# A change to a kernel

A Trainium2 kernel in Tile. Each change is traced through the code before it is run; then its result is given, and at the end why.

## The inputs

From the reference program:

~~~python
D_MODEL = 1024
BATCH = 1
SEQ = 256
DEPTH = 2
RET_HEADS = 4
RET_DK = 64
RET_DV = 128
RET_CHUNK = 128
ROPE_BASE = 10000.0
POOL_GROUPS = 4
POOL_DIM = 128
POOL_WINDOWS = (2, 4, 8, 16)
GDN_HEADS = 4
GDN_DK = 128
GDN_DV = 128
GDN_CONV = 4
GDN_CHUNK = 64
BRANCH_W = 512
N_BRANCH = 3
MOE_GROUPS = 4
MOE_EXPERTS_PER_GROUP = 4
MOE_TOP_K = 2
MOE_HIDDEN = 512
N_EXPERTS = MOE_GROUPS * MOE_EXPERTS_PER_GROUP
DEEPNORM_ALPHA = (2 * DEPTH) ** 0.25
DEEPNORM_BETA = (8 * DEPTH) ** -0.25
LN_EPS = 1e-5
RMS_EPS = 1e-6
IN_SIZES = (RET_HEADS * RET_DK, RET_HEADS * RET_DK, RET_HEADS * RET_DV, RET_HEADS * RET_DV,
            POOL_GROUPS * POOL_DIM,
            GDN_HEADS * GDN_DK, GDN_HEADS * GDN_DK, GDN_HEADS * GDN_DV, GDN_HEADS * GDN_DV,
            GDN_HEADS, GDN_HEADS,
            N_BRANCH * D_MODEL)
IN_COLS = sum(IN_SIZES)
kernel_name = "hybrid_retention_pool_gdn_hiermoe_deepnorm"
~~~

The reference program's inputs, by name, type and shape:

~~~text
x: float32 [1, 256, 1024]
w_in: float32 [2, 1024, 7176]
pool_w: float32 [2, 4, 128, 128]
pool_scale: float32 [2, 512]
conv_w: float32 [2, 4, 1536]
A_log: float32 [2, 4]
dt_bias: float32 [2, 4]
gdn_norm_w: float32 [2, 128]
w_branch: float32 [2, 3, 512, 1024]
w_out: float32 [2, 1024, 1024]
ln1_g: float32 [2, 1024]
ln1_b: float32 [2, 1024]
router_coarse_w: float32 [2, 1024, 4]
router_coarse_b: float32 [2, 4]
router_fine_w: float32 [2, 1024, 16]
router_fine_b: float32 [2, 16]
w_gate: float32 [2, 16, 1024, 512]
w_up: float32 [2, 16, 1024, 512]
w_down: float32 [2, 16, 512, 1024]
ln2_g: float32 [2, 1024]
ln2_b: float32 [2, 1024]
~~~

## The kernel

This version passes the check below. Parts that the changes do not touch are left out, as marked.

~~~python
import math
from contextlib import ExitStack
import numpy as np
import concourse.bass as bass
import concourse.tile as tile
from concourse import mybir
from concourse._compat import with_exitstack
F32 = mybir.dt.float32
F32R = mybir.dt.float32r
I32 = mybir.dt.int32
AF = mybir.ActivationFunctionType
ALU = mybir.AluOpType
AX = mybir.AxisListType
ET = mybir.EngineType
PSUM = bass.MemoryType.PSUM
P = 128
T = 256
D = 1024
DEPTH = 2
ALPHA = (2 * DEPTH) ** 0.25
LN_EPS = 1e-5
RMS_EPS = 1e-6
WINDOWS = (2, 4, 8, 16)
SLOTS = 32
NE = 16
PRE = 3
BIG = 1e30
COL = {"rqk": 0, "rv": 512, "rg": 1024, "pu": 1536, "gq": 2048, "gk": 2560, "gv": 3072, "gz": 3584,
       "ba": 4096, "gate": 4104}
GROUPS = (0, 2, 1, 3)
CONST = {}
CONST_W = 0
for _n, _w in (("ident", P), ("sel32", 32), ("sel4", 4), ("tri", P), ("ones", P), ("iota", P), ("rank", 4),
               ("rankg", 4), ("mhalf", 16)):
    CONST[_n] = (CONST_W, _w)
    CONST_W += _w
FIRST_W = CONST["tri"][0]
# ... lines 38 to 45 left out
def make_consts():
    c = np.zeros((P, CONST_W), np.float32)
    def put(name, a):
        o, w = CONST[name]
        c[:, o:o + w] = np.asarray(a, np.float64).reshape(P, w)
    j = np.arange(P)[:, None]
    i = np.arange(P)[None, :]
    causal = (j <= i) & (j // 64 == i // 64)
    put("ident", np.eye(P))
    put("lt", causal)
    put("maskd", np.where(causal, 0.0, -BIG))
    put("mlev", np.stack([(i // (2 * b) == j // (2 * b)) & ((i // b) % 2 == 1) & ((j // b) % 2 == 0)
                          for b in (1, 2, 4, 8, 16, 32)], 1))
    put("tri", j < i)
    put("ones", np.ones((P, P)))
    put("iota", np.broadcast_to(np.arange(P), (P, P)))
    t = np.arange(256)[None, :]
    band = []
    for w in WINDOWS:
        cnt = np.minimum(t + 1, w)
        band.append(((t - j >= 0) & (t - j < w)) / cnt - (t == j))
    band2 = [((i - j >= 0) & (i - j < w)) / w - (i == j) for w in WINDOWS]
    put("band", np.concatenate([np.concatenate(band, 1), np.concatenate(band2, 1)], 1))
    lg = np.log(1.0 - np.exp2(-5.0 - np.arange(4)))
    put("decay", np.stack([np.where(t >= j, np.exp(np.maximum(t - j, 0) * lg[h]), 0.0) for h in range(4)], 1) * 0.125)
    freq = (np.float32(10000.0) ** (-np.arange(32, dtype=np.float32) / np.float32(32))).astype(np.float32)
    ang = (np.arange(T, dtype=np.float32)[:, None] * freq[None, :]).astype(np.float32).astype(np.float64)
    ang = ang.reshape(2, P, 32).transpose(1, 0, 2)
    put("cos", np.cos(ang))
    put("sin", np.sin(ang))
    put("rank", np.broadcast_to(np.array([4.0, 3.0, 2.0, 1.0]), (P, 4)))
    put("rankg", np.broadcast_to(4.0 - np.array(GROUPS), (P, 4)))
    put("mhalf", np.full((P, 16), -0.5))
    put("sel32", j % 32 == np.arange(32)[None, :])
    put("sel4", j == 32 * np.arange(4)[None, :])
    return c
@with_exitstack
def trunk(ctx: ExitStack, tc: tile.TileContext, x, w_in, pool_w, pool_scale, conv_w, A_log, dt_bias, gdn_norm_w,
          w_branch, w_out, ln1_g, ln1_b, rc_w, rc_b, rf_w, rf_b, w_gate, w_up, w_down, ln2_g, ln2_b, consts, out,
          dbg=None):
    nc = tc.nc
    dbg = dbg or {}
    cpool = ctx.enter_context(tc.tile_pool(name="cpool", bufs=1))
    pool = ctx.enter_context(tc.tile_pool(name="pool", bufs=1))
    pa = ctx.enter_context(tc.tile_pool(name="pa", bufs=4, space=PSUM))
    pt = ctx.enter_context(tc.tile_pool(name="pt", bufs=4, space=PSUM))
    uid = [0]
    def mk(shape, tag, dt=F32, bufs=1, pool_=None):
        uid[0] += 1
        return (pool_ or pool).tile(shape, dt, tag=tag, name=f"{tag}_{uid[0]}", bufs=bufs)
    def ps_a():
        return mk([P, 512], "a", bufs=4, pool_=pa)
    def ps_t():
        return mk([P, 512], "t", bufs=4, pool_=pt)
    def ps4():
        return ps_t().rearrange("p (h i) -> p h i", h=4)
    def ps2():
        return ps_t().rearrange("p (h i) -> p h i", h=2)
    def page(tag, dt=F32, bufs=1, n=1024):
        return mk([P, n], tag, dt, bufs)
    def h4(t):
        return t.rearrange("p (h i) -> p h i", h=4)
    def bh4(t):
        return t.rearrange("p (b h i) -> p b h i", b=2, h=4)
    def dump(name, ap):
        if name in dbg:
            nc.gpsimd.dma_start(dbg[name], ap)
    def small(tag, shape, dt=F32, bufs=1):
        return mk(shape, "s_" + tag, dt, bufs)
    xt = cpool.tile([P, 2, D], F32, name="xt")
    cst = cpool.tile([P, DENSE_0], F32, name="cst")
    for b in range(2):
        nc.sync.dma_start(xt[:, b, :], x[0, b * P:(b + 1) * P, :])
        if b == 0:
            nc.sync.dma_start(cst[:, 0:FIRST_W], consts[:, 0:FIRST_W])
    R = [mk([P, 2048], f"R{i}") for i in range(5)]
    Mb = [mk([P, 2048], f"M{i}") for i in range(10)]
    def C(name):
        o, w = CONST[name]
        if o < DENSE_0:
            return cst[:, o:o + w]
        if o < DENSE_1:
            return Mb[8][:, o - DENSE_0:o - DENSE_0 + w]
        return Mb[9][:, o - DENSE_1:o - DENSE_1 + w]
    ident, lt, maskd, tri, ones = C("ident"), C("lt"), C("maskd"), C("tri"), C("ones")
    sel32, sel4 = C("sel32"), C("sel4")
    mlev = C("mlev").rearrange("p (l i) -> p l i", l=6)
    iota = C("iota")
    band0 = C("band")[:, 0:1024].rearrange("p (g t) -> p g t", g=4)
    band1 = C("band")[:, 1024:1536].rearrange("p (g t) -> p g t", g=4)
    decay = C("decay").rearrange("p (h t) -> p h t", h=4)
    cosb = C("cos").rearrange("p (b f) -> p b f", b=2)
    sinb = C("sin").rearrange("p (b f) -> p b f", b=2)
    chan = cpool.tile([P, 104], F32, name="chan")
    def load_prep():
        nc.sync.dma_start(cst[:, FIRST_W:], consts[:, FIRST_W:DENSE_0])
        prep = page("zs", bufs=2, n=512)
        nc.sync.dma_start(prep[0:96, 0:P], conv_w.rearrange("l i (c p) -> (l i c) p", p=P))
        nc.sync.dma_start(prep[96:104, 0:P], pool_scale.rearrange("l (g p) -> (l g) p", p=P))
        pch = ps_t()
        nc.tensor.transpose(pch[:, 0:104], prep[0:104, 0:P], ident[0:104, 0:104])
        nc.vector.tensor_copy(chan, pch[:, 0:104])
    ring = list(R)
    def unit(src, cond=None):
        r = ring.pop(0)
        ring.append(r)
        view = r.rearrange("p (a b) -> p a b", a=src.shape[1])
        if cond is None:
            nc.sync.dma_start(view, src)
        else:
            nc.sync.dma_start(view, src, cond=cond)
        return view
    def rows(ap2):
        return ap2.rearrange("(p k) c -> p k c", p=P)
    def kp(ap2):
        return ap2.rearrange("(k p) c -> p k c", p=P)
    def rstd_of(src_var, n, eps, tag):
        ve = small(tag + "v", [P, n])
        nc.vector.tensor_scalar_add(ve, src_var, eps)
        r = small(tag, [P, n])
        nc.gpsimd.tensor_tensor(r, ve, C("mhalf")[:, 0:n], op=ALU.pow)
        return r
    def layer_norm(b, halves, g_bc, b_bc):
        st = small("lnst", [P, 2, 6], bufs=2)
        mv = small("lnmv", [P, 2], bufs=2)
        for c in range(2):
            nc.vector.bn_stats(st[:, c, :], halves[c])
        nc.vector.bn_aggr(mv, st)
        r = rstd_of(mv[:, 1:2], 1, LN_EPS, "lnr")
        for c in range(2):
            s = slice(512 * c, 512 * c + 512)
            nc.vector.scalar_tensor_tensor(xt[:, b, s], halves[c], mv[:, 0:1], g_bc[:, s], op0=ALU.subtract, op1=ALU.mult)
        for c in range(2):
            s = slice(512 * c, 512 * c + 512)
            nc.vector.scalar_tensor_tensor(xt[:, b, s], xt[:, b, s], r, b_bc[:, s], op0=ALU.mult, op1=ALU.add)
    def bcast(t, src, n):
        nc.gpsimd.dma_start(t[:, 0:n], src.to_broadcast([P, n]))
        return t[:, 0:n]
    def transpose_rows(src, b, evac):
        s = src.rearrange("p (c k) -> p k c", k=8)
        for q in range(2):
            p = ps4()
            for j in range(4):
                nc.tensor.transpose(p[:, j, :], s[:, 4 * q + j, :], ident)
            evac(p, slice(4 * q, 4 * q + 4), slice(b * P, (b + 1) * P))
    def split_evac(hi, lo):
        def f(p, ks, ts_):
            nc.scalar.copy(hi[:, ks, ts_], p)
            nc.vector.tensor_sub(lo[:, ks, ts_], p, hi[:, ks, ts_])
        return f
    def split_w(src):
        wh = mk([P, 1024], "wh", F32R, 3)
        wl = mk([P, 1024], "wl", F32R, 2)
        nc.scalar.copy(wh, src)
        nc.vector.tensor_sub(wl, src, wh)
        return wh, wl
    def mm3(acc, hi, lo, wh, wl, first, last):
        nc.tensor.matmul(acc, hi, wh, start=first, stop=False)
        nc.tensor.matmul(acc, lo, wh, start=False, stop=False)
        nc.tensor.matmul(acc, hi, wl, start=False, stop=last)
    def mh(t):
        return t[:, None, :].to_broadcast([P, 4, P])
    def flat(v):
        return v.rearrange("p a b -> p (a b)")
    tbs = [slice(0, P), slice(P, T)]
    for l in range(DEPTH):
        xh = mk([P, 8, T], "xh", F32R)
        xl = mk([P, 8, T], "xl", F32R)
        for b in range(2):
            transpose_rows(xt[:, b, :], b, split_evac(xh, xl))
        def proj(c0):
            acc = [ps_a(), ps_a()]
            for hf in range(2):
                u = unit(rows(w_in[l])[:, 4 * hf:4 * hf + 4, c0:c0 + 512])
                for q in range(2):
                    wh, wl = split_w(flat(u[:, 2 * q:2 * q + 2, :]))
                    for kk in range(2):
                        k = 4 * hf + 2 * q + kk
                        s = slice(kk * 512, kk * 512 + 512)
                        for b in range(2):
                            mm3(acc[b], xh[:, k, tbs[b]], xl[:, k, tbs[b]], wh[:, s], wl[:, s], k == 0, k == 7)
            return acc
# ... lines 228 to 245 left out
                    def w(i):
                        c = l * 48 + i * 12 + ci * 4 + h
                        return chan[:, c:c + 1]
# ... lines 249 to 254 left out
        K = gdn_conv("gk", 1, h4(Mb[0][:, 0:1024]))
        Q = gdn_conv("gq", 0, h4(Mb[0][:, 1024:2048]))
        V = gdn_conv("gv", 2, h4(Mb[5][:, 0:1024]))
        def sm(tag, shape=None):
            return small(tag, shape or [P, 2, 4])
        wba = sm("wsm", [P, 8, 32])
# ... lines 261 to 276 left out
        def bc2(t):
            return t[:, None, :].to_broadcast([P, 2, 4])
# ... lines 279 to 308 left out
        for hh in range(2):
# ... lines 310 to 322 left out
        U, E = bh4(Mb[1][:, 0:1024]), bh4(Mb[1][:, 1024:2048])
# ... lines 324 to 404 left out
        WT = bh4(Mb[0][:, 0:1024])
        UU = U
# ... lines 407 to 416 left out
        GO = bh4(Mb[5][:, 0:1024])
# ... lines 418 to 458 left out
        def new_y():
            return mk([P, 4, T], "yh", F32R), mk([P, 4, T], "yl", F32R)
# ... lines 461 to 487 left out
        def transpose_y(src, b, yh, yl):
            p = ps4()
            for h in range(4):
                nc.tensor.transpose(p[:, h, :], src[:, h, :], ident)
            nc.scalar.copy(yh[:, :, tbs[b]], p)
            nc.vector.tensor_sub(yl[:, :, tbs[b]], p, yh[:, :, tbs[b]])
        acc = proj(COL["rqk"])
# ... lines 495 to 497 left out
        acc = proj(COL["rv"])
# ... lines 499 to 518 left out
        for hh in range(2):
# ... lines 520 to 540 left out
        acc = proj(COL["rg"])
# ... lines 542 to 550 left out
        acc = proj(COL["pu"])
# ... lines 552 to 582 left out
        acc = proj(COL["gz"])
        nwb = bcast(sm("row", [P, P]), gdn_norm_w[l:l + 1, :], P)
        nwz = Dm
        for b in range(2):
            nc.scalar.activation(nwz[:, b], h4(acc[b]), AF.Silu)
            nc.gpsimd.tensor_mul(nwz[:, b], nwz[:, b], mh(nwb))
            for h in range(4):
                nc.vector.scalar_tensor_tensor(GO[:, b, h, :], GO[:, b, h, :], orr[:, b, h:h + 1], nwz[:, b, h, :],
                                               op0=ALU.mult, op1=ALU.mult)
        yh, yl = new_y()
        for b in range(2):
            transpose_y(GO[:, b], b, yh, yl)
        lift(2, yh, yl)
        for b in range(2):
            dump(f"mixed{l}_{b}", mixed[b])
        mxh = mk([P, 8, T], "xh", F32R)
        mxl = mk([P, 8, T], "xl", F32R)
        for b in range(2):
            transpose_rows(mixed[b], b, split_evac(mxh, mxl))
        lng = bcast(page("tok", bufs=2), ln1_g[l:l + 1, :], D)
        lnb = bcast(page("tok", bufs=2), ln1_b[l:l + 1, :], D)
        acc = [[ps_a(), ps_a()], [ps_a(), ps_a()]]
        for u4 in range(4):
            u = unit(rows(w_out[l])[:, 2 * u4:2 * u4 + 2, :])
            ws = [split_w(u[:, kk, :]) for kk in range(2)]
            order = [(kk, b) for kk in range(2) for b in range(2)] if u4 < 3 else [(kk, b) for b in range(2) for kk in range(2)]
            for kk, b in order:
                k = 2 * u4 + kk
                wh, wl = ws[kk]
                for half in range(2):
                    s = slice(half * 512, half * 512 + 512)
                    mm3(acc[b][half], mxh[:, k, tbs[b]], mxl[:, k, tbs[b]], wh[:, s], wl[:, s], k == 0, k == 7)
        for b in range(2):
            for half in range(2):
                s = slice(half * 512, half * 512 + 512)
                nc.vector.scalar_tensor_tensor(xt[:, b, s], xt[:, b, s], ALPHA, acc[b][half], op0=ALU.mult, op1=ALU.add)
            layer_norm(b, [xt[:, b, 0:512], xt[:, b, 512:1024]], lng, lnb)
        dump(f"x1_{l}", xt)
        wr = small("wsm", [P, 8, 32])
        nc.vector.memset(wr, 0.0)
        rb = small("rb", [P, 20])
        for at, g, n in ((0, 0, 1), (1, 2, 1), (2, 1, 1), (3, 3, 1)):
            nc.gpsimd.dma_start(wr[:, :, at:at + n], rows(rc_w[l])[:, :, g:g + n])
            nc.gpsimd.dma_start(wr[:, :, 4 + 4 * at:4 + 4 * (at + n)], rows(rf_w[l])[:, :, 4 * g:4 * (g + n)])
            nc.gpsimd.dma_start(rb[:, at:at + n], rc_b[l:l + 1, g:g + n].to_broadcast([P, n]))
            nc.gpsimd.dma_start(rb[:, 4 + 4 * at:4 + 4 * (at + n)],
                                rf_b[l:l + 1, 4 * g:4 * (g + n)].to_broadcast([P, 4 * n]))
        xT = mk([P, 8, T], "xh")
        def ev32(p, ks, ts_):
            nc.scalar.copy(xT[:, ks, ts_], p)
        for b in range(2):
            transpose_rows(xt[:, b, :], b, ev32)
        p = ps_t()
        for i in range(2):
            for j in range(4):
                k = 4 * i + j
                nc.tensor.matmul(p[32 * j:32 * j + 32, 0:T], wr[:, k, :], xT[:, k, :],
                                 start=i == 0, stop=i == 1, tile_position=(0, 32 * j))
        part = page("zs", bufs=2, n=512)
        nc.vector.tensor_copy(part[:, 0:T], p[:, 0:T])
        plg = ps_t()[:, 0:40].rearrange("p (b c) -> p b c", b=2)
        for b in range(2):
            nc.tensor.matmul(plg[:, b, :], part[:, tbs[b]], sel32[:, 0:20], start=True, stop=True)
        lg = small("lg", [P, 2, 20])
        nc.vector.tensor_tensor(lg, plg, rb[:, None, :].to_broadcast([P, 2, 20]), op=ALU.add)
        xth = [mk([P, D], "wh", F32R, 3) for b in range(2)]
        xtl = [mk([P, D], "wl", F32R, 2) for b in range(2)]
        for b in range(2):
            nc.scalar.copy(xth[b], xt[:, b, :])
            nc.gpsimd.tensor_sub(xtl[b], xt[:, b, :], xth[b])
        def first_max(eq, tag, rank):
            v = small("fm_v", [P, 2, 4], bufs=2)
            nc.vector.tensor_tensor(v, eq, rank[:, None, :].to_broadcast([P, 2, 4]), op=ALU.mult)
            m = small("fm_m", [P, 2], bufs=2)
            nc.vector.tensor_reduce(m, v, axis=AX.X, op=ALU.max)
            o = small(tag, [P, 2, 4])
            nc.vector.tensor_tensor(o, v, m[:, :, None].to_broadcast([P, 2, 4]), op=ALU.is_equal)
            return o
        def b4(t):
            return t[:, :, None].to_broadcast([P, 2, 4])
        mx, cm, eq = small("mx", [P, 2]), small("cm", [P, 2, 4]), small("eq", [P, 2, 4])
        nc.vector.tensor_reduce(mx, lg[:, :, 0:4], axis=AX.X, op=ALU.max)
        nc.vector.tensor_sub(cm, lg[:, :, 0:4], b4(mx))
        nc.vector.tensor_single_scalar(eq, cm, 0.0, op=ALU.is_equal)
        ohg = first_max(eq, "ohg", C("rankg"))
        fs, fsel = small("fs", [P, 2, 4, 4]), small("fsel", [P, 2, 4])
        og_b = ohg[:, :, :, None].to_broadcast([P, 2, 4, 4])
        nc.vector.tensor_tensor(fs, lg[:, :, 4:20].rearrange("p b (g e) -> p b g e", g=4), og_b, op=ALU.mult)
        nc.vector.tensor_reduce(fsel, fs.rearrange("p b g e -> p b e g"), axis=AX.X, op=ALU.add)
        mf = small("mf", [P, 2])
        nc.vector.tensor_reduce(mf, fsel, axis=AX.X, op=ALU.max)
        nc.vector.tensor_sub(fsel, fsel, b4(mf))
        nc.vector.tensor_single_scalar(eq, fsel, 0.0, op=ALU.is_equal)
        oh1 = first_max(eq, "oh1", C("rank"))
        f2, m2 = small("f2", [P, 2, 4]), small("m2", [P, 2])
        nc.vector.scalar_tensor_tensor(f2, oh1, -3e38, fsel, op0=ALU.mult, op1=ALU.add)
        nc.vector.tensor_reduce(m2, f2, axis=AX.X, op=ALU.max)
        nc.vector.tensor_tensor(eq, f2, b4(m2), op=ALU.is_equal)
        oh2 = first_max(eq, "oh2", C("rank"))
        hit = small("hit", [P, 2, 4])
        nc.vector.tensor_add(hit, oh1, oh2)
        sel = small("sel", [P, 2, 4, 4])
        og_r = ohg[:, :, None, :].to_broadcast([P, 2, 4, 4])
        nc.vector.tensor_tensor(sel, og_r, hit[:, :, :, None].to_broadcast([P, 2, 4, 4]), op=ALU.mult)
        sel = sel.rearrange("p b e g -> p b (e g)")
        pp = ps_t()[:, 0:48].rearrange("p (b c) -> p b c", b=3)
        nc.tensor.matmul(pp[:, 0, :], tri, sel[:, 0, :], start=True, stop=True)
        nc.tensor.matmul(pp[:, 1, :], ones, sel[:, 0, :], start=True, stop=False)
        nc.tensor.matmul(pp[:, 1, :], tri, sel[:, 1, :], start=False, stop=True)
        nc.tensor.matmul(pp[:, 2, :], ones, sel[:, 0, :], start=True, stop=False)
        nc.tensor.matmul(pp[:, 2, :], ones, sel[:, 1, :], start=False, stop=True)
        pos = small("pos", [P, 2, 16])
        nc.vector.scalar_tensor_tensor(pos, pp[:, 0:2, :], 1.0, sel, op0=ALU.add, op1=ALU.mult)
        nc.vector.tensor_scalar_add(pos, pos, -1.0)
        G = mk([P, 2, NE, SLOTS], "wh", F32R, 3)
        for b in range(2):
            nc.vector.tensor_tensor(G[:, b], pos[:, b, :, None].to_broadcast([P, NE, SLOTS]),
                                    iota[:, None, 0:SLOTS].to_broadcast([P, NE, SLOTS]), op=ALU.is_equal)
        cnt = small("cnt", [P, 16], I32)
        nc.vector.tensor_copy(cnt, pp[:, 2, :])
        acc = [[ps_a(), ps_a()], [ps_a(), ps_a()]]
        aid = small("row", [P, P])
        nc.gpsimd.tensor_scalar_mul(aid, ident, ALPHA)
        for b in range(2):
            for half in range(2):
                nc.tensor.matmul(acc[b][half], aid, xt[:, b, half * 512:half * 512 + 512], start=True, stop=False)
        xg = [mk([P, 4, NE * SLOTS], "xl"), mk([P, 4, NE * SLOTS], "xh")]
        for k in range(8):
            p = ps_t()
            for b in range(2):
                for i, xx in enumerate((xth[b], xtl[b])):
                    nc.tensor.matmul(p, xx.rearrange("p (c k) -> p k c", k=8)[:, k, :],
                                     G[:, b].rearrange("p e s -> p (e s)"), start=b + i == 0, stop=b + i == 2)
            if k % 2:
                nc.scalar.copy(xg[k // 4][:, k % 4, :], p)
            else:
                nc.vector.tensor_copy(xg[k // 4][:, k % 4, :], p)
        ce, pg = small("ce", [P, 2, 4]), small("pg", [P, 2])
        e2, w1 = small("e2", [P, 2]), small("w1", [P, 2])
        nc.scalar.activation(ce, cm, AF.Exp)
        nc.scalar.activation(e2, m2, AF.Exp)
        nc.vector.tensor_reduce(pg, ce, axis=AX.X, op=ALU.add)
        nc.vector.reciprocal(pg, pg)
        nc.vector.tensor_scalar_add(w1, e2, 1.0)
        nc.vector.reciprocal(w1, w1)
        nc.vector.tensor_mul(w1, w1, pg)
        nc.vector.tensor_mul(e2, e2, w1)
        we = small("we", [P, 2, 4])
        nc.vector.tensor_tensor(we, oh1, b4(w1), op=ALU.mult)
        nc.vector.tensor_tensor(oh2, oh2, b4(e2), op=ALU.mult)
        nc.vector.tensor_add(we, we, oh2)
        comb = small("comb", [P, 2, 4, 4])
        nc.vector.tensor_tensor(comb, og_r, we[:, :, :, None].to_broadcast([P, 2, 4, 4]), op=ALU.mult)
        comb = comb.rearrange("p b e g -> p b (e g)")
        dump(f"comb{l}", comb)
        gwT = page("tok", bufs=2).rearrange("p (q t) -> p q t", q=4)
        Gw = []
        for b in range(2):
            t = page("t2", bufs=2, n=512)
            nc.gpsimd.tensor_tensor(t.rearrange("p (e s) -> p e s", e=NE), G[:, b].bitcast(F32),
                                    comb[:, b, :, None].to_broadcast([P, NE, SLOTS]), op=ALU.mult)
            Gw.append(t)
        for q in range(4):
            p = ps_t()
            for b in range(2):
                nc.tensor.transpose(p[:, tbs[b]], Gw[b][:, q * P:(q + 1) * P], ident)
            nc.scalar.copy(gwT[:, q, :], p[:, 0:T])
        def scatter(gT, y, last=False):
            for b in range(2):
                for half in range(2):
                    nc.tensor.matmul(acc[b][half], gT[:, tbs[b]], y[:, half * 512:half * 512 + 512], start=False, stop=last)
        def picks(e, base, tag):
            gg = page(tag, bufs=2, n=512).rearrange("p (w b s) -> p w b s", w=2, b=2)
            for b in range(2):
                nc.vector.tensor_scalar(gg[:, 0, b, :], iota, float(base), pos[:, b, e:e + 1], op0=ALU.add, op1=ALU.is_equal)
                nc.vector.tensor_scalar_mul(gg[:, 1, b, :], gg[:, 0, b, :], comb[:, b, e:e + 1])
            return gg
        def overflow(gg, wg, wu, wd, split):
            if split:
                xo = [mk([P, 8, P], "yh", F32R), mk([P, 8, P], "yl", F32R)]
            else:
                xo = [mk([P, 8, P], "yh")]
            for q in range(2):
                p = ps4()
                for j in range(4):
                    for b in range(2):
                        nc.tensor.matmul(p[:, j, :], xt[:, b, :].rearrange("p (c k) -> p k c", k=8)[:, 4 * q + j, :],
                                         gg[:, 0, b, :], start=b == 0, stop=b == 1)
                nc.scalar.copy(xo[0][:, 4 * q:4 * q + 4, :], p)
                if split:
                    nc.vector.tensor_sub(xo[1][:, 4 * q:4 * q + 4, :], p, xo[0][:, 4 * q:4 * q + 4, :])
            pr = ps_t(), ps_t()
            for p, w in zip(pr, (wg, wu)):
                for hf in range(2):
                    for q in range(2):
                        if split:
                            wh, wl = split_w(flat(w[hf][:, 2 * q:2 * q + 2, :]))
                        for kk in range(2):
                            k = 4 * hf + 2 * q + kk
                            s = slice(kk * 512, kk * 512 + 512)
                            if split:
                                mm3(p, xo[0][:, k, :], xo[1][:, k, :], wh[:, s], wl[:, s], k == 0, k == 7)
                            else:
                                nc.tensor.matmul(p, xo[0][:, k, :], w[hf][:, 2 * q + kk, :], start=k == 0, stop=k == 7)
            goT = mk([P, T], "yl")
            p = ps_t()
            for b in range(2):
                nc.tensor.transpose(p[:, tbs[b]], gg[:, 1, b, :], ident)
            nc.scalar.copy(goT[:, 0:T], p[:, 0:T])
            ho = page("zs", bufs=2, n=512)
            nc.scalar.activation(ho, pr[0], AF.Silu)
            nc.vector.tensor_mul(ho, ho, pr[1])
            p = ps4()
            for k in range(4):
                nc.tensor.transpose(p[:, k, :], ho[:, k * P:(k + 1) * P], ident)
            if split:
                hoT = [mk([P, 4, P], "zs", F32R, 2), mk([P, 4, P], "ul", F32R, 2)]
                nc.scalar.copy(hoT[0], p)
                nc.vector.tensor_sub(hoT[1], p, hoT[0])
            else:
                hoT = [h4(page("zs", bufs=2, n=512))]
                nc.scalar.copy(hoT[0], p)
            yo = mk([P, D], "yh")
            py = ps_t(), ps_t()
            for k in range(4):
                wk = wd[k // 2][:, k % 2, :]
                if split:
                    wh, wl = split_w(wk)
                for half in range(2):
                    s = slice(half * 512, half * 512 + 512)
                    if split:
                        mm3(py[half], hoT[0][:, k, :], hoT[1][:, k, :], wh[:, s], wl[:, s], k == 0, k == 3)
                    else:
                        nc.tensor.matmul(py[half], hoT[0][:, k, :], wk[:, s], start=k == 0, stop=k == 3)
            nc.scalar.copy(yo[:, 0:512], py[0])
            nc.vector.tensor_copy(yo[:, 512:1024], py[1])
            scatter(goT, yo)
        ring[:] = [Mb[i] for i in (0, 1, 2, 3, 4, 8, 7, 9, 6, 5)] + ring
        state = {}
        def gate_up(e):
            cond = None
            if e >= PRE:
                cond = nc.sync.value_load(cnt[0:1, e:e + 1], min_val=0, max_val=T) > 0
            we_ = GROUPS[e % 4] * 4 + e // 4
            wg = [unit(rows(w_gate[l, we_])[:, 4 * i:4 * i + 4, :], cond) for i in range(2)]
            wu = [unit(rows(w_up[l, we_])[:, 4 * i:4 * i + 4, :], cond) for i in range(2)]
            wd = [unit(kp(w_down[l, we_])[:, 2 * i:2 * i + 2, :], cond) for i in range(2)]
            es = slice(e * SLOTS, (e + 1) * SLOTS)
            p = ps_t()
            for k in range(8):
                for j, w in enumerate((wg, wg, wu, wu)):
                    c = (j % 2) * 256
                    nc.tensor.matmul(p[32 * j:32 * j + 32, 0:256], xg[k // 4][:, k % 4, es],
                                     w[k // 4][:, k % 4, c:c + 256], start=k == 0, stop=k == 7, tile_position=(0, 32 * j))
            hh = page("ul", bufs=2, n=512)
            nc.scalar.activation(hh[64:128, 0:256], p[0:64, 0:256], AF.Silu)
            nc.vector.tensor_mul(hh[64:128, 256:512], hh[64:128, 0:256], p[64:128, 0:256])
            state[e] = (wg, wu, wd, hh, picks(e, SLOTS, "t2"))
        ybuf = [None]
        def down(e):
            wg, wu, wd, hh, gg = state.pop(e)
            p = ps_t()[:, 0:128].rearrange("p (c s) -> p c s", c=2)
            for c in range(2):
                nc.tensor.transpose(p[:, c, :], hh[64:128, 256 + c * P:256 + (c + 1) * P], ident[64:128, 64:128])
            hT = small("hT", [P, 2, 2, SLOTS], bufs=2)
            nc.vector.tensor_copy(hT, p.rearrange("p c (f s) -> p f c s", f=2))
            p = ps_t()
            for k in range(4):
                for j in range(4):
                    nc.tensor.matmul(p[32 * j:32 * j + 32, 0:256], hT[:, k // 2, k % 2, :],
                                     wd[k // 2][:, k % 2, 256 * j:256 * j + 256], start=k == 0, stop=k == 3,
                                     tile_position=(0, 32 * j))
            if e % 4 == 0:
                ybuf[0] = page(f"mix{e // 4 % 2}")
            y = ybuf[0]
            ys = slice(32 * (e % 4), 32 * (e % 4) + 32)
            for j in range(4):
                f = nc.scalar.copy if j % 2 else nc.vector.tensor_copy
                f(y[ys, 256 * j:256 * j + 256], p[32 * j:32 * j + 32, 0:256])
            n = nc.values_load(cnt[0:1, e:e + 1], engines=[ET.PE, ET.DVE, ET.Activation], min_val=0, max_val=T)
            with tc.If(n > SLOTS):
                with tc.If(n > SLOTS + P):
                    overflow(picks(e, SLOTS + P, "zs"), wg, wu, wd, False)
                overflow(gg, wg, wu, wd, True)
            if e % 4 == 3:
                scatter(gwT[:, e // 4, :], y, e == NE - 1)
        for e in range(NE):
            gate_up(e)
            down(e)
        ring[:] = [r for r in ring if any(r is x_ for x_ in R)]
        lng = bcast(page("tok", bufs=2), ln2_g[l:l + 1, :], D)
        lnb = bcast(page("mix0"), ln2_b[l:l + 1, :], D)
        for b in range(2):
            layer_norm(b, acc[b], lng, lnb)
        dump(f"x2_{l}", xt)
    for b in range(2):
        nc.sync.dma_start(out[0, b * P:(b + 1) * P, :], xt[:, b, :])
_INS = ["x", "w_in", "pool_w", "pool_scale", "conv_w", "A_log", "dt_bias", "gdn_norm_w", "w_branch", "w_out",
        "ln1_g", "ln1_b", "router_coarse_w", "router_coarse_b", "router_fine_w", "router_fine_b",
        "w_gate", "w_up", "w_down", "ln2_g", "ln2_b"]
_OUTS = [((1, T, D), "float32")]
def kernel(**inputs):
    import concourse.bacc as _bacc
    from concourse.bass_utils import run_bass_kernel_spmd as _run
    nc = _bacc.Bacc("TRN2", target_bir_lowering=False, num_devices=1)
    arrays, args = {}, []
    inputs = dict(inputs, consts=make_consts())
    for name in _INS + ["consts"]:
        a = np.ascontiguousarray(inputs[name])
        arrays[f"in_{name}_dram"] = a
        args.append(nc.dram_tensor(f"in_{name}_dram", a.shape, mybir.dt.from_np(a.dtype), kind="ExternalInput").ap())
    for i, (shape, dtype) in enumerate(_OUTS):
        dt = mybir.dt.from_np(np.dtype(dtype))
        args.append(nc.dram_tensor(f"out_{i}_dram", shape, dt, kind="ExternalOutput").ap())
    with tile.TileContext(nc) as tc:
        trunk(tc, *args)
    r = _run(nc, [arrays], core_ids=[0])
    return r.results[0]["out_0_dram"]
~~~

## The check

Each version is built for the chip and then run in the instruction-level simulator with its race detector on. The run must end, and the outputs must be finite and agree with the reference within bounds. A version can fail by a data race, a semaphore race, a deadlock, NaN or inf, wrong values, a read of memory that it has not written, or a refusal by the build. The simulator fills memory that was never written with NaN and refuses most reads of bytes that still belong to an earlier tile. Tile gives a tile its slot at its first write; tiles of one tag take their slots in the order in which the code first writes them, while other ready work may be reordered; a deadlock over slots is found when the kernel is built.

## Change 1, to the kernel above

~~~diff
--- before.py
+++ after.py
@@ -8,6 +8,7 @@
 F32 = mybir.dt.float32
 F32R = mybir.dt.float32r
 I32 = mybir.dt.int32
+BF16 = mybir.dt.bfloat16
 AF = mybir.ActivationFunctionType
 ALU = mybir.AluOpType
 AX = mybir.AxisListType
@@ -58,7 +59,7 @@
                           for b in (1, 2, 4, 8, 16, 32)], 1))
     put("tri", j < i)
     put("ones", np.ones((P, P)))
-    put("iota", np.broadcast_to(np.arange(P), (P, P)))
+    put("iota", np.broadcast_to(np.arange(1, P + 1), (P, P)))
     t = np.arange(256)[None, :]
     band = []
     for w in WINDOWS:
@@ -137,12 +138,16 @@
     cosb = C("cos").rearrange("p (b f) -> p b f", b=2)
     sinb = C("sin").rearrange("p (b f) -> p b f", b=2)
     chan = cpool.tile([P, 104], F32, name="chan")
+    trib = cpool.tile([P, P], BF16, name="trib")
+    onesb = cpool.tile([P, P], BF16, name="onesb")
     def load_prep():
         nc.sync.dma_start(cst[:, FIRST_W:], consts[:, FIRST_W:DENSE_0])
         prep = page("zs", bufs=2, n=512)
         nc.sync.dma_start(prep[0:96, 0:P], conv_w.rearrange("l i (c p) -> (l i c) p", p=P))
         nc.sync.dma_start(prep[96:104, 0:P], pool_scale.rearrange("l (g p) -> (l g) p", p=P))
         pch = ps_t()
+        nc.vector.tensor_copy(trib, tri)
+        nc.vector.tensor_copy(onesb, ones)
         nc.tensor.transpose(pch[:, 0:104], prep[0:104, 0:P], ident[0:104, 0:104])
         nc.vector.tensor_copy(chan, pch[:, 0:104])
     ring = list(R)
@@ -645,67 +650,63 @@
             nc.tensor.matmul(plg[:, b, :], part[:, tbs[b]], sel32[:, 0:20], start=True, stop=True)
         lg = small("lg", [P, 2, 20])
         nc.vector.tensor_tensor(lg, plg, rb[:, None, :].to_broadcast([P, 2, 20]), op=ALU.add)
+        acc = [[ps_a(), ps_a()], [ps_a(), ps_a()]]
+        aid = small("row", [P, P])
+        nc.gpsimd.tensor_scalar_mul(aid, ident, ALPHA)
+        for b in range(2):
+            for half in range(2):
+                nc.tensor.matmul(acc[b][half], aid, xt[:, b, half * 512:half * 512 + 512], start=True, stop=False)
         xth = [mk([P, D], "wh", F32R, 3) for b in range(2)]
         xtl = [mk([P, D], "wl", F32R, 2) for b in range(2)]
         for b in range(2):
             nc.scalar.copy(xth[b], xt[:, b, :])
             nc.gpsimd.tensor_sub(xtl[b], xt[:, b, :], xth[b])
-        def first_max(eq, tag, rank):
-            v = small("fm_v", [P, 2, 4], bufs=2)
-            nc.vector.tensor_tensor(v, eq, rank[:, None, :].to_broadcast([P, 2, 4]), op=ALU.mult)
-            m = small("fm_m", [P, 2], bufs=2)
-            nc.vector.tensor_reduce(m, v, axis=AX.X, op=ALU.max)
-            o = small(tag, [P, 2, 4])
-            nc.vector.tensor_tensor(o, v, m[:, :, None].to_broadcast([P, 2, 4]), op=ALU.is_equal)
-            return o
         def b4(t):
             return t[:, :, None].to_broadcast([P, 2, 4])
-        mx, cm, eq = small("mx", [P, 2]), small("cm", [P, 2, 4]), small("eq", [P, 2, 4])
-        nc.vector.tensor_reduce(mx, lg[:, :, 0:4], axis=AX.X, op=ALU.max)
-        nc.vector.tensor_sub(cm, lg[:, :, 0:4], b4(mx))
-        nc.vector.tensor_single_scalar(eq, cm, 0.0, op=ALU.is_equal)
-        ohg = first_max(eq, "ohg", C("rankg"))
-        fs, fsel = small("fs", [P, 2, 4, 4]), small("fsel", [P, 2, 4])
-        og_b = ohg[:, :, :, None].to_broadcast([P, 2, 4, 4])
-        nc.vector.tensor_tensor(fs, lg[:, :, 4:20].rearrange("p b (g e) -> p b g e", g=4), og_b, op=ALU.mult)
-        nc.vector.tensor_reduce(fsel, fs.rearrange("p b g e -> p b e g"), axis=AX.X, op=ALU.add)
-        mf = small("mf", [P, 2])
-        nc.vector.tensor_reduce(mf, fsel, axis=AX.X, op=ALU.max)
-        nc.vector.tensor_sub(fsel, fsel, b4(mf))
-        nc.vector.tensor_single_scalar(eq, fsel, 0.0, op=ALU.is_equal)
-        oh1 = first_max(eq, "oh1", C("rank"))
-        f2, m2 = small("f2", [P, 2, 4]), small("m2", [P, 2])
-        nc.vector.scalar_tensor_tensor(f2, oh1, -3e38, fsel, op0=ALU.mult, op1=ALU.add)
-        nc.vector.tensor_reduce(m2, f2, axis=AX.X, op=ALU.max)
-        nc.vector.tensor_tensor(eq, f2, b4(m2), op=ALU.is_equal)
-        oh2 = first_max(eq, "oh2", C("rank"))
-        hit = small("hit", [P, 2, 4])
-        nc.vector.tensor_add(hit, oh1, oh2)
-        sel = small("sel", [P, 2, 4, 4])
+        def first_of(vals, level, rank, tag, keep=None):
+            v, m, o = small(tag + "v", [P, 2, 4]), small(tag + "m", [P, 2]), small(tag, [P, 2, 4])
+            for b in range(2):
+                nc.vector.scalar_tensor_tensor(v[:, b], vals[:, b], level[:, b:b + 1], rank, op0=ALU.is_equal, op1=ALU.mult)
+                if keep is not None:
+                    nc.vector.scalar_tensor_tensor(v[:, b], keep[:, b], 0.0, v[:, b], op0=ALU.is_equal, op1=ALU.mult)
+                nc.vector.tensor_reduce(m[:, b:b + 1], v[:, b], axis=AX.X, op=ALU.max)
+                nc.vector.tensor_scalar(o[:, b], v[:, b], m[:, b:b + 1], None, op0=ALU.is_equal)
+            return o
+        mx, fs, fsel = small("mx", [P, 2]), small("fs", [P, 2, 4, 4]), small("fsel", [P, 2, 4])
+        for b in range(2):
+            nc.vector.tensor_reduce(mx[:, b:b + 1], lg[:, b, 0:4], axis=AX.X, op=ALU.max)
+        ohg = first_of(lg[:, :, 0:4], mx, C("rankg"), "ohg")
+        for b in range(2):
+            nc.vector.tensor_tensor(fs[:, b], lg[:, b, 4:20].rearrange("p (g e) -> p g e", g=4),
+                                    ohg[:, b, :, None].to_broadcast([P, 4, 4]), op=ALU.mult)
+            nc.vector.tensor_reduce(fsel[:, b], fs[:, b].rearrange("p g e -> p e g"), axis=AX.X, op=ALU.add)
+        m1, m2, f2 = small("m1", [P, 2]), small("m2", [P, 2]), small("f2", [P, 2, 4])
+        for b in range(2):
+            nc.vector.tensor_reduce(m1[:, b:b + 1], fsel[:, b], axis=AX.X, op=ALU.max)
+        oh1 = first_of(fsel, m1, C("rank"), "oh1")
+        for b in range(2):
+            nc.vector.scalar_tensor_tensor(f2[:, b], oh1[:, b], -3e38, fsel[:, b], op0=ALU.mult, op1=ALU.add)
+            nc.vector.tensor_reduce(m2[:, b:b + 1], f2[:, b], axis=AX.X, op=ALU.max)
+        oh2 = first_of(fsel, m2, C("rank"), "oh2", oh1)
+        hit, sel = small("hit", [P, 2, 4]), small("sel", [P, 2, 4, 4], BF16)
         og_r = ohg[:, :, None, :].to_broadcast([P, 2, 4, 4])
-        nc.vector.tensor_tensor(sel, og_r, hit[:, :, :, None].to_broadcast([P, 2, 4, 4]), op=ALU.mult)
-        sel = sel.rearrange("p b e g -> p b (e g)")
-        pp = ps_t()[:, 0:48].rearrange("p (b c) -> p b c", b=3)
-        nc.tensor.matmul(pp[:, 0, :], tri, sel[:, 0, :], start=True, stop=True)
-        nc.tensor.matmul(pp[:, 1, :], ones, sel[:, 0, :], start=True, stop=False)
-        nc.tensor.matmul(pp[:, 1, :], tri, sel[:, 1, :], start=False, stop=True)
-        nc.tensor.matmul(pp[:, 2, :], ones, sel[:, 0, :], start=True, stop=False)
-        nc.tensor.matmul(pp[:, 2, :], ones, sel[:, 1, :], start=False, stop=True)
+        for b in range(2):
+            nc.vector.tensor_add(hit[:, b], oh1[:, b], oh2[:, b])
+            nc.vector.tensor_tensor(sel[:, b], og_r[:, b], hit[:, b, :, None].to_broadcast([P, 4, 4]), op=ALU.mult)
+        sel = sel.rearrange("p b e g -> p (b e g)")
+        pp = ps_t()[:, 0:48]
+        nc.tensor.matmul(pp[:, 0:32], trib, sel, start=True, stop=False)
+        nc.tensor.matmul(pp[:, 16:32], onesb, sel[:, 0:16], start=False, stop=True)
+        nc.tensor.matmul(pp[:, 32:48], onesb, sel[:, 0:16], start=True, stop=False)
+        nc.tensor.matmul(pp[:, 32:48], onesb, sel[:, 16:32], start=False, stop=True)
         pos = small("pos", [P, 2, 16])
-        nc.vector.scalar_tensor_tensor(pos, pp[:, 0:2, :], 1.0, sel, op0=ALU.add, op1=ALU.mult)
-        nc.vector.tensor_scalar_add(pos, pos, -1.0)
+        nc.vector.scalar_tensor_tensor(pos.rearrange("p b e -> p (b e)"), pp[:, 0:32], 1.0, sel, op0=ALU.add, op1=ALU.mult)
         G = mk([P, 2, NE, SLOTS], "wh", F32R, 3)
         for b in range(2):
             nc.vector.tensor_tensor(G[:, b], pos[:, b, :, None].to_broadcast([P, NE, SLOTS]),
                                     iota[:, None, 0:SLOTS].to_broadcast([P, NE, SLOTS]), op=ALU.is_equal)
         cnt = small("cnt", [P, 16], I32)
-        nc.vector.tensor_copy(cnt, pp[:, 2, :])
-        acc = [[ps_a(), ps_a()], [ps_a(), ps_a()]]
-        aid = small("row", [P, P])
-        nc.gpsimd.tensor_scalar_mul(aid, ident, ALPHA)
-        for b in range(2):
-            for half in range(2):
-                nc.tensor.matmul(acc[b][half], aid, xt[:, b, half * 512:half * 512 + 512], start=True, stop=False)
+        nc.vector.tensor_copy(cnt, pp[:, 32:48])
         xg = [mk([P, 4, NE * SLOTS], "xl"), mk([P, 4, NE * SLOTS], "xh")]
         for k in range(8):
             p = ps_t()
@@ -719,8 +720,10 @@
                 nc.vector.tensor_copy(xg[k // 4][:, k % 4, :], p)
         ce, pg = small("ce", [P, 2, 4]), small("pg", [P, 2])
         e2, w1 = small("e2", [P, 2]), small("w1", [P, 2])
-        nc.scalar.activation(ce, cm, AF.Exp)
-        nc.scalar.activation(e2, m2, AF.Exp)
+        nc.vector.tensor_sub(ce, lg[:, :, 0:4], b4(mx))
+        nc.vector.tensor_sub(e2, m2, m1)
+        nc.scalar.activation(ce, ce, AF.Exp)
+        nc.scalar.activation(e2, e2, AF.Exp)
         nc.vector.tensor_reduce(pg, ce, axis=AX.X, op=ALU.add)
         nc.vector.reciprocal(pg, pg)
         nc.vector.tensor_scalar_add(w1, e2, 1.0)
@@ -818,57 +821,68 @@
             nc.vector.tensor_copy(yo[:, 512:1024], py[1])
             scatter(goT, yo)
         ring[:] = [Mb[i] for i in (0, 1, 2, 3, 4, 8, 7, 9, 6, 5)] + ring
-        state = {}
-        def gate_up(e):
-            cond = None
-            if e >= PRE:
-                cond = nc.sync.value_load(cnt[0:1, e:e + 1], min_val=0, max_val=T) > 0
+        spv = nc.values_load_multi_w_load_instructions(cnt[0:1, :], engines=[ET.SP], min_val=0, max_val=T)[1]
+        cntv = nc.values_load_multi_w_load_instructions(cnt[0:1, :], engines=[ET.PE, ET.DVE, ET.Activation],
+                                                        min_val=0, max_val=T)[1]
+        def fetch(e):
+            cond = spv[e] > 0 if e >= PRE else None
             we_ = GROUPS[e % 4] * 4 + e // 4
-            wg = [unit(rows(w_gate[l, we_])[:, 4 * i:4 * i + 4, :], cond) for i in range(2)]
-            wu = [unit(rows(w_up[l, we_])[:, 4 * i:4 * i + 4, :], cond) for i in range(2)]
-            wd = [unit(kp(w_down[l, we_])[:, 2 * i:2 * i + 2, :], cond) for i in range(2)]
+            wg, wu, wd = [], [], []
+            for i in range(2):
+                wg.append(unit(rows(w_gate[l, we_])[:, 4 * i:4 * i + 4, :], cond))
+                wu.append(unit(rows(w_up[l, we_])[:, 4 * i:4 * i + 4, :], cond))
+            for i in range(2):
+                wd.append(unit(kp(w_down[l, we_])[:, 2 * i:2 * i + 2, :], cond))
+            return wg, wu, wd
+        def gate_up(e, half, w, p):
             es = slice(e * SLOTS, (e + 1) * SLOTS)
-            p = ps_t()
-            for k in range(8):
-                for j, w in enumerate((wg, wg, wu, wu)):
+            for k in range(4 * half, 4 * half + 4):
+                for j in range(4):
                     c = (j % 2) * 256
                     nc.tensor.matmul(p[32 * j:32 * j + 32, 0:256], xg[k // 4][:, k % 4, es],
-                                     w[k // 4][:, k % 4, c:c + 256], start=k == 0, stop=k == 7, tile_position=(0, 32 * j))
+                                     w[j // 2][half][:, k % 4, c:c + 256], start=k == 0, stop=k == 7,
+                                     tile_position=(0, 32 * j))
+        y = None
+        w = fetch(0)
+        p = ps_t()
+        gate_up(0, 0, w, p)
+        for e in range(NE):
+            gate_up(e, 1, w, p)
+            if e % 4 == 0:
+                if y is not None:
+                    scatter(gwT[:, e // 4 - 1, :], y)
+                y = page(f"mix{e // 4 % 2}")
             hh = page("ul", bufs=2, n=512)
             nc.scalar.activation(hh[64:128, 0:256], p[0:64, 0:256], AF.Silu)
             nc.vector.tensor_mul(hh[64:128, 256:512], hh[64:128, 0:256], p[64:128, 0:256])
-            state[e] = (wg, wu, wd, hh, picks(e, SLOTS, "t2"))
-        ybuf = [None]
-        def down(e):
-            wg, wu, wd, hh, gg = state.pop(e)
+            gg = picks(e, SLOTS, "t2")
+            if e + 1 < NE:
+                w_next = fetch(e + 1)
+                p_next = ps_t()
+                gate_up(e + 1, 0, w_next, p_next)
             p = ps_t()[:, 0:128].rearrange("p (c s) -> p c s", c=2)
             for c in range(2):
                 nc.tensor.transpose(p[:, c, :], hh[64:128, 256 + c * P:256 + (c + 1) * P], ident[64:128, 64:128])
-            hT = small("hT", [P, 2, 2, SLOTS], bufs=2)
+            hT = small("hT", [P, 2, 2, SLOTS])
             nc.vector.tensor_copy(hT, p.rearrange("p c (f s) -> p f c s", f=2))
             p = ps_t()
             for k in range(4):
                 for j in range(4):
                     nc.tensor.matmul(p[32 * j:32 * j + 32, 0:256], hT[:, k // 2, k % 2, :],
-                                     wd[k // 2][:, k % 2, 256 * j:256 * j + 256], start=k == 0, stop=k == 3,
+                                     w[2][k // 2][:, k % 2, 256 * j:256 * j + 256], start=k == 0, stop=k == 3,
                                      tile_position=(0, 32 * j))
-            if e % 4 == 0:
-                ybuf[0] = page(f"mix{e // 4 % 2}")
-            y = ybuf[0]
+            y4 = page("zs", bufs=2, n=256)
+            nc.scalar.copy(y4, p[:, 0:256])
             ys = slice(32 * (e % 4), 32 * (e % 4) + 32)
             for j in range(4):
-                f = nc.scalar.copy if j % 2 else nc.vector.tensor_copy
-                f(y[ys, 256 * j:256 * j + 256], p[32 * j:32 * j + 32, 0:256])
-            n = nc.values_load(cnt[0:1, e:e + 1], engines=[ET.PE, ET.DVE, ET.Activation], min_val=0, max_val=T)
-            with tc.If(n > SLOTS):
-                with tc.If(n > SLOTS + P):
-                    overflow(picks(e, SLOTS + P, "zs"), wg, wu, wd, False)
-                overflow(gg, wg, wu, wd, True)
-            if e % 4 == 3:
-                scatter(gwT[:, e // 4, :], y, e == NE - 1)
-        for e in range(NE):
-            gate_up(e)
-            down(e)
+                nc.gpsimd.tensor_copy(y[ys, 256 * j:256 * j + 256], y4[32 * j:32 * j + 32, :])
+            with tc.If(cntv[e] > SLOTS):
+                with tc.If(cntv[e] > SLOTS + P):
+                    overflow(picks(e, SLOTS + P, "zs"), w[0], w[1], w[2], False)
+                overflow(gg, w[0], w[1], w[2], True)
+            if e + 1 < NE:
+                w, p = w_next, p_next
+        scatter(gwT[:, NE // 4 - 1, :], y, True)
         ring[:] = [r for r in ring if any(r is x_ for x_ in R)]
         lng = bcast(page("tok", bufs=2), ln2_g[l:l + 1, :], D)
         lnb = bcast(page("mix0"), ln2_b[l:l + 1, :], D)
~~~

### Trace

1. The hunks, in order.
- `BF16` is defined.
- `iota` becomes 1..128; it is read by `G` and `picks`.
- `trib`, `onesb`: two bf16 [128,128] tiles in `cpool`, copied from `tri`, `ones` in `load_prep`.
- The `acc` seed (four `pa` banks, `aid` in tag `s_row`) moves ahead of the routing.
- `first_of` replaces `first_max`; `sel` turns bf16; `pp` takes four matmuls over 48 columns; `pos` loses its -1.
- `ce`, `e2` are subtracted on VectorE, then exponentiated in place.
- All 16 counts are loaded into registers at once; `fetch` reorders ring units; the first half of expert e+1 is issued before the down step of e; `hT` has one slot; `y4` (tag `zs`) feeds GpSimd copies into `y`; `scatter` is delayed.

2. Who writes `trib` and `onesb`? `cst[:, FIRST_W:]` is loaded on the first line of `load_prep`, `FIRST_W` is the offset of `tri`, and both copies follow it in the trace. The call of `load_prep` is left out, as are parts of `gdn_conv` and `lift`; no printed line reads `iota` outside `G` and `picks`.

3. Slot numbers. `pos = (pp + 1) * sel`: a selected token with r predecessors has r+1, an unselected one has 0. `G` compares with 1..32, so r = 0..31 lands in slots 0..31 and 0 matches nothing. `picks` with base 32 covers 33..160, with base 160 covers 161..288, and at most 256 tokens exist. The conditions `> SLOTS` and `> SLOTS + P` are count > 32 and count > 160, which meet those ranges without gap.

4. Does the second `start=True` in the `pp` bank spoil a sum? The Trainium skill, PSUM — Partial Sum Buffer, says a first matmul clears the written-bits of the whole bank on its quadrants and leaves the data, and that the last-matmul flag has no effect.
- Matmul 1 writes 0:32 and sets those bits: earlier tokens within each block.
- Matmul 2 adds the block-0 totals onto 16:32.
- Matmul 3 clears the bits and writes 32:48; columns 0:32 are finished and are only read afterwards.
- Matmul 4 adds onto 32:48.
Both operands are bf16 holding 0 or 1, the sums are fp32 up to 256, all exact. The `pos` instruction has one PSUM input.

5. `first_of`. For `ohg`: `(lg == mx) * rankg`, ranks 4,2,3,1 are distinct and positive, so the maximum picks one entry. For `oh2`: `f2` equals `fsel` exactly where `oh1` is 0, so `m2` is a value of `fsel`. On a tie m2 = m1 the winner also matches, and `(keep == 0) * v` removes it, leaving the next one. `e2 = exp(m2 - m1)` equals the old value, where `fsel` had been shifted by `mf`; `ce = exp(lg - mx)` equals the old `exp(cm)`. Both tiles are written by the `tensor_sub` before the activation reads them. No printed line still names `cm`, `eq` or `mf`.

6. The moved seed. The four `a` slots were last held by the `w_out` accumulators, whose final reader is the `ALPHA` add ahead of `layer_norm`. `xt` is not written between `layer_norm` and the old position, so the seed reads the same x. `nwb`, the earlier `s_row` tile in the printed lines, is last read in the `gz` loop.

7. Is a ring buffer overwritten while in use? The ring has 10 + 5 = 15 entries; expert e takes units 6e..6e+5 modulo 15.
- e=0: entries 0..5; `fetch(1)` takes 6..11 while 0..5 wait for down and overflow.
- e=1: `fetch(2)` takes 12,13,14,0,1,2; entries 0..2 belong to expert 0, whose `If` is already traced.
- e=14: expert 14 holds 84..89, entries 9..14; `fetch(15)` holds 90..95, entries 0..5.
Twelve live entries fit in fifteen. With `PRE = 3`, 18 unconditional loads fill all 15 entries, so a skipped load leaves finite weights against zero `xg` columns.

8. Indices of `gate_up`. `w[j // 2]` is `wg` for j=0,1 and `wu` for j=2,3; `[half]` equals `k // 4` over k = 4·half..4·half+3. `start` falls on k=0, `stop` on k=7, each j on its own quadrant. Between the halves no matmul targets the bank of `p_next`, because it is a live tile of its own.

9. Do four `t` slots suffice with `p_next` held across the `If`? Before the `If`: gate `p` of e is released by `tensor_mul`, which needs nothing later; `p_next`, the transpose tile and the down tile make at most four with it. Inside `overflow`: `p_next`, `pr[0]`, `pr[1]` and the `goT` tile are four, exactly. The `goT` tile is freed by its `scalar.copy`, `pr` by Silu and the multiply, and none of these needs a further `t` slot. The `ps4` tile and `py[0]`, `py[1]` with `p_next` are again at most four. No writer waits on the second half of e+1.

10. Tag `zs`, two slots. `y4` is freed by four GpSimd copies that depend only on `scalar.copy(y4, ...)` and on the slot of `y`. Inner overflow: `gg` and `ho` take the two slots, and `hoT` takes that of `gg` after the `goT` transposes. Outer overflow: `ho` and `hoT[0]`. Tag `ul`: `hh` is finished before `hoT[1]`. The single `hT` of e+1 waits for the down matmuls of e, which are traced earlier.

11. `y` and `scatter`. e=0 opens `mix0`; e=4 scatters `gwT[:, 0]` with the full `mix0` and opens `mix1`; e=8 scatters group 1 and reopens `mix0`, whose reader ran at e=4; e=12 scatters group 2; the last line scatters group 3 from `mix1` with `stop`. All 128 rows and 1024 columns are written by four experts times four j. `lnb` takes `mix0` after the scatter at e=12.

12. Are the GpSimd copies legal? Both operands are fp32 in SBUF, so the PSUM ban is met through `y4`. `p[:, 0:256]` is fully written on 128 partitions. For e=1, j=2 the copy reads partitions 64..95 and writes 32..63: both start on a quadrant, but they differ. The Trainium skill, GPSIMD Engine Reference, ties ordinary work of a core to its own 16 partitions, yet also describes a Pool instruction reading partitions that another core wrote; whether a copy with shifted start partitions is refused it does not state. Its warning on consecutive Pool instructions concerns read after write, and these four copies read ScalarE data and write disjoint columns. This point stays open.

13. Registers. Sixteen counts are loaded on SP and on each of PE, DVE and ACT before the loop, and those still to be read stay live in it. Registers are limited, and the Trainium skill does not say how many an engine has. The loads follow `tensor_copy(cnt, pp[:, 32:48])`, and the branch body uses only those three engines.

14. Weighing. Values, ring, banks and slots close on printed lines, with `t` slots at exactly four. No fault is certain on any schedule. The riskiest new access is the shifted GpSimd read of `y4`, ordered by `nc.scalar.copy(y4, p[:, 0:256])` before it and by the `zs` release after it. A refusal at build over that shift or over registers is the main remaining possibility, then a slot deadlock around the `If`. The version is expected to pass.

Verdict before the run: it passes the check (chance of passing: 66 in 100).

### Result

The version deadlocked.

~~~text
DeadlockException: Deadlock detected!
Tile s_row_1835_10461 (needed by I-10462, InstTensorScalarPtr from kernel.py::655) is waiting for a slot of tag 's_row' of pool 'pool' (bufs=1); all of that tag's slots are held by s_row_1745_9947.
Tile s_wsm_1820_10397 (needed by I-10398, InstMemset from kernel.py::627) is waiting for a slot of tag 's_wsm' of pool 'pool' (bufs=1); all of that tag's slots are held by s_wsm_1483_8462.
Tile t2_587_3579 (needed by I-3580, InstTensorScalarPtr from kernel.py::760) is waiting for a slot of tag 't2' of pool 'pool' (bufs=2); all of that tag's slots are held by t2_467_2929, t2_527_3254.
Tile t_475_2993 (needed by I-2985, BassTileConditionalBlock from kernel.py::879) is waiting for a slot of tag 't' of pool 'pt' (bufs=4); only 1 of that tag's slots is held (by t_468_2940), but this control-flow block can't start until as many are free as its body uses.
If the tiles on a line above must be live at the same time, raise bufs= for their tag or give some of them another tag.
  line 911, in kernel: with tile.TileContext(nc) as tc:
~~~

## Trying a fix

The root line of the message is that of `t_475`: the conditional block at line 879 needs `t` slots, of four only one is held, by `t_468`, and the block starts only when as many are free as its body uses. Counting `mk` calls from `t2_467`, the `gg` of e=0, gives `t_468` as `p_next` and `t_475` as the first PSUM tile of the inner `overflow`. `p_next` is freed by the `tensor_mul` after `gate_up(e, 1, w, p)`, which is traced behind the block. So the block waits for a slot that is released only after it; `t2_587`, `s_row` and `s_wsm` are waits behind that. The hoisted `gate_up(e + 1, 0, w_next, p_next)` set it off. A repair must free `p_next` before the `If`. Finishing the second half and the Silu there keeps the hoist, and all eight PSUM banks are already assigned.

~~~diff
--- before.py
+++ after.py
@@ -843,17 +843,20 @@
                                      w[j // 2][half][:, k % 4, c:c + 256], start=k == 0, stop=k == 7,
                                      tile_position=(0, 32 * j))
+        def gated(p):
+            hh = page("ul", bufs=2, n=512)
+            nc.scalar.activation(hh[64:128, 0:256], p[0:64, 0:256], AF.Silu)
+            nc.vector.tensor_mul(hh[64:128, 256:512], hh[64:128, 0:256], p[64:128, 0:256])
+            return hh
         y = None
         w = fetch(0)
         p = ps_t()
         gate_up(0, 0, w, p)
+        gate_up(0, 1, w, p)
+        hh = gated(p)
         for e in range(NE):
-            gate_up(e, 1, w, p)
             if e % 4 == 0:
                 if y is not None:
                     scatter(gwT[:, e // 4 - 1, :], y)
                 y = page(f"mix{e // 4 % 2}")
-            hh = page("ul", bufs=2, n=512)
-            nc.scalar.activation(hh[64:128, 0:256], p[0:64, 0:256], AF.Silu)
-            nc.vector.tensor_mul(hh[64:128, 256:512], hh[64:128, 0:256], p[64:128, 0:256])
             gg = picks(e, SLOTS, "t2")
             if e + 1 < NE:
@@ -877,4 +880,7 @@
             for j in range(4):
                 nc.gpsimd.tensor_copy(y[ys, 256 * j:256 * j + 256], y4[32 * j:32 * j + 32, :])
+            if e + 1 < NE:
+                gate_up(e + 1, 1, w_next, p_next)
+                hh_next = gated(p_next)
             with tc.If(cntv[e] > SLOTS):
                 with tc.If(cntv[e] > SLOTS + P):
@@ -882,5 +888,5 @@
                 overflow(gg, w[0], w[1], w[2], True)
             if e + 1 < NE:
-                w, p = w_next, p_next
+                w, hh = w_next, hh_next
         scatter(gwT[:, NE // 4 - 1, :], y, True)
         ring[:] = [r for r in ring if any(r is x_ for x_ in R)]
~~~

Every `t` tile traced before the `If` now has its last reader before it, and later `t` tiles cannot be written first, so all four slots come free. The new load is on `ul`: `hh` of e+1 stays live across the block while `hoT[1]` needs one slot, two in all, which fit. The ring still holds at most twelve live entries of fifteen. Hidden risks are the sixteen counts loaded per engine and the shifted GpSimd copies; passing is more likely than not. Chance of passing: 73 in 100.

The patched version passed the check.

The run confirms that with `p_next` read out before the `If` the build orders the kernel, and that its values hold; the patched version was not run on a chip. The patch cures the fault. The first half still precedes the down step, but the block of e now comes after the second half of e+1 and its weights. Moving the first half behind the block would also leave the slot free at its entry, at the loss of that overlap, so "A repair must free `p_next` before the `If`" was too strict.

## Why change 1 failed

The rule comes from the message: this control-flow block starts only when as many slots of tag `t` are free as its body uses. Each `overflow` makes eight `t` tiles (2 + 2 + 1 + 1 + 2), and three free slots were refused, so the body claims all four. Before the change the `p` tile of `gate_up` and the two of `down` were read out ahead of the `If`.

On a chip. The build stops while the instructions are being ordered, so no program exists and nothing reaches a chip.

The trace in hindsight. Step 9 asked the right question and closed it wrongly: "Inside `overflow`: `p_next`, `pr[0]`, `pr[1]` and the `goT` tile are four, exactly." The count of live tiles is right. The step assumed without checking that tiles inside an `If` take and return slots one at a time, as in straight code. Tile schedules the block as one unit and wants its `t` slots free at entry. So "No writer waits on the second half of e+1" is false: the whole block waits on it. Reordering cannot help: `hoT[1]` in the body and `hh` of e+1 share tag `ul`, whose first writes keep the order of the code, and `p_next` is released only after `hh` is written.

The printed code showed both halves: an `overflow` that cycles many `t` tiles against `bufs=4`, and `w, p = w_next, p_next` carrying a `t` tile past the block, which the old `down` never did. Step 14 saw zero margin yet ranked this last. Its claims that the slots close on printed lines and that "No fault is certain on any schedule" are false: the slot of `p_next` is missing at the block's entry on every schedule.

The doubts of steps 12 and 13 were not faults for the check: the patched version keeps the shifted GpSimd copies and the sixteen-count loads, and it passed.

To carry over. When a change pipelines work so that a tile is written before a `tc.If` and released after it, check whether the body allocates from the same tag. For a tag in which the body uses no tile that already holds a slot, as with `t` here, the slots that the body uses must be free at entry, and a body that cycles many tiles through the tag can claim all of them, so a count of peak live tiles does not close the question.
